# Expert loop: the transposed hidden activations are handed from TensorE through ScalarE to the down projection in two halves

A Trainium2 kernel in raw Bass, reviewed for correctness before it was run.

## The reference

~~~python
import math
import jax, jax.numpy as jnp
from jax import lax
import numpy as np
D_MODEL = 1024
BATCH = 1
SEQ = 256
DEPTH = 1
N_MEM = 256
N_HEADS_A = 8
HEAD_DIM_A = 64
WIDTH_A = N_HEADS_A * HEAD_DIM_A
DILATED_PATTERNS = ((128, 1), (512, 4), (2048, 16))
N_HEADS_B = 8
QK_NOPE_DIM = 64
QK_ROPE_DIM = 32
V_DIM_B = 64
WIDTH_B = N_HEADS_B * V_DIM_B
Q_LORA_RANK = 256
KV_LORA_RANK = 128
ROPE_THETA = 10000.0
MIX_WIDTH = WIDTH_A + WIDTH_B
IN_PROJ_WIDTH = 3 * WIDTH_A + Q_LORA_RANK + KV_LORA_RANK + QK_ROPE_DIM
NUM_BUCKETS = 32
MAX_DISTANCE = 1024
N_HEADS_MEM = 4
HEAD_DIM_MEM = D_MODEL // N_HEADS_MEM
N_EXPERTS = 32
TOP_K = 4
D_EXPERT = D_MODEL
SWIGLU_LIMIT = 7.0
SWIGLU_ALPHA = 1.702
EXPERT_BLOCK = 256
Q_BLOCK = 128
EPS = 1e-6
NEG_INF = -1e30
kernel_name = "hybrid_dilated_mla_moe_encoder"
def rmsnorm(x, g):
    xf = x.astype(jnp.float32)
    y = xf * lax.rsqrt(jnp.mean(xf * xf, axis=-1, keepdims=True) + EPS)
    return (y * g.astype(jnp.float32)).astype(x.dtype)
def rope_cos_sin(positions):
    inv_freq = ROPE_THETA ** (-jnp.arange(0, QK_ROPE_DIM, 2, dtype=jnp.float32) / QK_ROPE_DIM)
    ang = positions.astype(jnp.float32)[..., None] * inv_freq
    return jnp.cos(ang), jnp.sin(ang)
def apply_rope(x, cos, sin):
    x1, x2 = jnp.split(x.astype(jnp.float32), 2, axis=-1)
    return jnp.concatenate([x1 * cos - x2 * sin, x1 * sin + x2 * cos], axis=-1).astype(x.dtype)
def rel_bucket(rel):
    nb = NUM_BUCKETS // 2
    max_exact = nb // 2
    ret = (rel > 0).astype(jnp.int32) * nb
    n = jnp.abs(rel)
    nf = jnp.maximum(n, max_exact).astype(jnp.float32)
    large = max_exact + (jnp.log(nf / max_exact) / math.log(MAX_DISTANCE / max_exact)
                         * (nb - max_exact)).astype(jnp.int32)
    large = jnp.minimum(large, nb - 1)
    return ret + jnp.where(n < max_exact, n, large)
def dilated_attention(q, k, v, positions, rel_bias):
    b, s = q.shape[:2]
    n_blocks = s // Q_BLOCK
    scale = HEAD_DIM_A ** -0.5
    def block(i):
        q0 = i * Q_BLOCK
        qb = lax.dynamic_slice_in_dim(q, q0, Q_BLOCK, axis=1)
        qpos = lax.dynamic_slice_in_dim(positions, q0, Q_BLOCK, axis=1)
        qidx = q0 + jnp.arange(Q_BLOCK)
        outs, lses = [], []
        for window, dil in DILATED_PATTERNS:
            half = window // (2 * dil)
            offs = jnp.arange(-half, half + 1) * dil
            kidx = qidx[:, None] + offs[None, :]
            valid = (kidx >= 0) & (kidx < s)
            kidx = jnp.clip(kidx, 0, s - 1)
            kg = k[:, kidx]
            vg = v[:, kidx]
            rel = positions[:, kidx] - qpos[:, :, None]
            bias = rel_bias[rel_bucket(rel)]
            sc = (jnp.einsum('bqhd,bqkhd->bqkh', qb, kg).astype(jnp.float32) * scale
                  + bias.astype(jnp.float32))
            sc = jnp.where(valid[None, :, :, None], sc, NEG_INF)
            lse = jax.nn.logsumexp(sc, axis=2)
            p = jnp.exp(sc - lse[:, :, None, :])
            outs.append(jnp.einsum('bqkh,bqkhd->bqhd', p, vg.astype(jnp.float32)))
            lses.append(lse)
        wts = jax.nn.softmax(jnp.stack(lses, axis=0), axis=0)
        o = jnp.sum(wts[..., None] * jnp.stack(outs, axis=0), axis=0)
        return o.astype(q.dtype)
    o = lax.map(block, jnp.arange(n_blocks))
    return o.transpose(1, 0, 2, 3, 4).reshape(b, s, WIDTH_A)
def mla_attention(q_nope, q_pe, k_nope, k_pe, v):
    b, s = q_nope.shape[:2]
    nb = s // Q_BLOCK
    scale = (QK_NOPE_DIM + QK_ROPE_DIM) ** -0.5
    def to_blocks(t):
        return t.reshape(b, nb, Q_BLOCK, *t.shape[2:]).swapaxes(0, 1)
    def block(args):
        qn, qp = args
        sc = (jnp.einsum('bqhd,bkhd->bhqk', qn, k_nope)
              + jnp.einsum('bqhr,bkr->bhqk', qp, k_pe)).astype(jnp.float32) * scale
        p = jax.nn.softmax(sc, axis=-1)
        return jnp.einsum('bhqk,bkhd->bqhd', p.astype(v.dtype), v)
    o = lax.map(block, (to_blocks(q_nope), to_blocks(q_pe)))
    return o.swapaxes(0, 1).reshape(b, s, WIDTH_B)
def hybrid_mixer(xn, positions, cos, sin, w_in, g_q_a, w_q_b, g_kv_a, w_kv_b,
                 rel_bias, g_out_a, g_out_b, w_o):
    b, s, _ = xn.shape
    z = xn @ w_in
    cuts = [WIDTH_A, 2 * WIDTH_A, 3 * WIDTH_A, 3 * WIDTH_A + Q_LORA_RANK,
            3 * WIDTH_A + Q_LORA_RANK + KV_LORA_RANK]
    qa, ka, va, zq, zkv, zkpe = jnp.split(z, cuts, axis=-1)
    shp_a = (b, s, N_HEADS_A, HEAD_DIM_A)
    o_a = dilated_attention(qa.reshape(shp_a), ka.reshape(shp_a), va.reshape(shp_a),
                            positions, rel_bias)
    q = (rmsnorm(zq, g_q_a) @ w_q_b).reshape(b, s, N_HEADS_B, QK_NOPE_DIM + QK_ROPE_DIM)
    q_nope, q_pe = jnp.split(q, [QK_NOPE_DIM], axis=-1)
    q_pe = apply_rope(q_pe, cos[:, :, None, :], sin[:, :, None, :])
    kv = (rmsnorm(zkv, g_kv_a) @ w_kv_b).reshape(b, s, N_HEADS_B, QK_NOPE_DIM + V_DIM_B)
    k_nope, v_b = jnp.split(kv, [QK_NOPE_DIM], axis=-1)
    k_pe = apply_rope(zkpe, cos, sin)
    o_b = mla_attention(q_nope, q_pe, k_nope, k_pe, v_b)
    o = jnp.concatenate([rmsnorm(o_a, g_out_a), rmsnorm(o_b, g_out_b)], axis=-1)
    return o @ w_o
def memory_cross_attention(hn, mem, g_mem, w_mq, w_mkv, w_mo):
    b, s, _ = hn.shape
    m = mem.shape[1]
    q = (hn @ w_mq).reshape(b, s, N_HEADS_MEM, HEAD_DIM_MEM)
    kv = (rmsnorm(mem, g_mem) @ w_mkv).reshape(b, m, 2, N_HEADS_MEM, HEAD_DIM_MEM)
    k, v = kv[:, :, 0], kv[:, :, 1]
    sc = jnp.einsum('bqhd,bmhd->bhqm', q, k).astype(jnp.float32) * HEAD_DIM_MEM ** -0.5
    p = jax.nn.softmax(sc, axis=-1)
    o = jnp.einsum('bhqm,bmhd->bqhd', p.astype(v.dtype), v).reshape(b, s, D_MODEL)
    return o @ w_mo
def moe_ffn(hn, w_router, b_router, w_gate_up, b_gate_up, w_down, b_down):
    b, s, d = hn.shape
    t = b * s
    xt = hn.reshape(t, d)
    logits = (xt @ w_router + b_router).astype(jnp.float32)
    top_val, top_idx = lax.top_k(logits, TOP_K)
    gates = jax.nn.softmax(top_val, axis=-1)
    n_assign = t * TOP_K
    flat_e = top_idx.reshape(-1)
    order = jnp.argsort(flat_e)
    sorted_e = flat_e[order]
    sorted_tok = (order // TOP_K).astype(jnp.int32)
    counts = jnp.bincount(flat_e, length=N_EXPERTS)
    padded = ((counts + EXPERT_BLOCK - 1) // EXPERT_BLOCK) * EXPERT_BLOCK
    ends = jnp.cumsum(padded)
    pad_start = ends - padded
    start = jnp.cumsum(counts) - counts
    dest = pad_start[sorted_e] + (jnp.arange(n_assign) - start[sorted_e])
    n_blk = -(-n_assign // EXPERT_BLOCK) + N_EXPERTS
    m_pad = n_blk * EXPERT_BLOCK
    tok_buf = jnp.zeros((m_pad,), jnp.int32).at[dest].set(sorted_tok)
    gate_buf = jnp.zeros((m_pad,), xt.dtype).at[dest].set(
        gates.reshape(-1)[order].astype(xt.dtype))
    block_expert = jnp.clip(
        jnp.searchsorted(ends, jnp.arange(n_blk) * EXPERT_BLOCK, side='right'),
        0, N_EXPERTS - 1)
    def expert_block(args):
        e, tok = args
        xb = xt[tok]
        gu = xb @ w_gate_up[e] + b_gate_up[e]
        gate, up = jnp.split(gu, 2, axis=-1)
        gate = jnp.minimum(gate, SWIGLU_LIMIT)
        up = jnp.clip(up, -SWIGLU_LIMIT, SWIGLU_LIMIT)
        hmid = (up + 1.0) * (gate * jax.nn.sigmoid(SWIGLU_ALPHA * gate))
        return hmid @ w_down[e] + b_down[e]
    out = lax.map(expert_block, (block_expert, tok_buf.reshape(n_blk, EXPERT_BLOCK)))
    out = out.reshape(m_pad, d) * gate_buf[:, None]
    y = jnp.zeros((t, d), xt.dtype).at[tok_buf].add(out)
    return y.reshape(b, s, d)
def setup_inputs(seed: int = 0) -> dict:
    key = jax.random.key(seed)
    ks = jax.random.split(key, 32)
    f32 = jnp.float32
    L = DEPTH
    def nrm(k, shape, scale):
        return jax.random.normal(k, shape, f32) * scale
    def gain(k, shape):
        return 1.0 + 0.05 * jax.random.normal(k, shape, f32)
    x = nrm(ks[0], (BATCH, SEQ, D_MODEL), 1.0)
    mem = nrm(ks[1], (BATCH, N_MEM, D_MODEL), 1.0)
    positions = (jnp.arange(SEQ, dtype=jnp.int32)[None, :]
                 + jax.random.randint(ks[2], (BATCH, 1), 0, 1024, dtype=jnp.int32))
    return {
        "x": x,
        "mem": mem,
        "positions": positions,
        "g_mix": gain(ks[3], (L, D_MODEL)),
        "w_in": nrm(ks[4], (L, D_MODEL, IN_PROJ_WIDTH), D_MODEL ** -0.5),
        "g_q_a": gain(ks[5], (L, Q_LORA_RANK)),
        "w_q_b": nrm(ks[6], (L, Q_LORA_RANK, N_HEADS_B * (QK_NOPE_DIM + QK_ROPE_DIM)), Q_LORA_RANK ** -0.5),
        "g_kv_a": gain(ks[7], (L, KV_LORA_RANK)),
        "w_kv_b": nrm(ks[8], (L, KV_LORA_RANK, N_HEADS_B * (QK_NOPE_DIM + V_DIM_B)), KV_LORA_RANK ** -0.5),
        "rel_bias": nrm(ks[9], (NUM_BUCKETS, N_HEADS_A), 0.5),
        "g_out_a": gain(ks[10], (L, WIDTH_A)),
        "g_out_b": gain(ks[11], (L, WIDTH_B)),
        "w_o": nrm(ks[12], (L, MIX_WIDTH, D_MODEL), MIX_WIDTH ** -0.5),
        "g_xattn": gain(ks[13], (L, D_MODEL)),
        "g_mem": gain(ks[14], (L, D_MODEL)),
        "w_mq": nrm(ks[15], (L, D_MODEL, D_MODEL), D_MODEL ** -0.5),
        "w_mkv": nrm(ks[16], (L, D_MODEL, 2 * D_MODEL), D_MODEL ** -0.5),
        "w_mo": nrm(ks[17], (L, D_MODEL, D_MODEL), D_MODEL ** -0.5),
        "g_moe": gain(ks[18], (L, D_MODEL)),
        "w_router": nrm(ks[19], (L, D_MODEL, N_EXPERTS), D_MODEL ** -0.5),
        "b_router": nrm(ks[20], (L, N_EXPERTS), 0.01),
        "w_gate_up": nrm(ks[21], (L, N_EXPERTS, D_MODEL, 2 * D_EXPERT), D_MODEL ** -0.5),
        "b_gate_up": nrm(ks[22], (L, N_EXPERTS, 2 * D_EXPERT), 0.02),
        "w_down": nrm(ks[23], (L, N_EXPERTS, D_EXPERT, D_MODEL), D_EXPERT ** -0.5),
        "b_down": nrm(ks[24], (L, N_EXPERTS, D_MODEL), 0.02),
        "g_final": gain(ks[25], (D_MODEL,)),
    }
def reference(x, mem, positions, g_mix, w_in, g_q_a, w_q_b, g_kv_a, w_kv_b, rel_bias,
              g_out_a, g_out_b, w_o, g_xattn, g_mem, w_mq, w_mkv, w_mo, g_moe,
              w_router, b_router, w_gate_up, b_gate_up, w_down, b_down, g_final):
    cos, sin = rope_cos_sin(positions)
    h = x
    for l in range(DEPTH):
        h = h + hybrid_mixer(rmsnorm(h, g_mix[l]), positions, cos, sin, w_in[l], g_q_a[l],
                             w_q_b[l], g_kv_a[l], w_kv_b[l], rel_bias, g_out_a[l],
                             g_out_b[l], w_o[l])
        h = h + memory_cross_attention(rmsnorm(h, g_xattn[l]), mem, g_mem[l], w_mq[l],
                                       w_mkv[l], w_mo[l])
        h = h + moe_ffn(rmsnorm(h, g_moe[l]), w_router[l], b_router[l], w_gate_up[l],
                        b_gate_up[l], w_down[l], b_down[l])
    return rmsnorm(h, g_final)
_drawn_inputs = setup_inputs
def setup_inputs(seed=0):
    import zlib
    import numpy as np
    out = dict(_drawn_inputs(seed))
    spreads = {}
    factors = {'g_xattn': 3.959, 'g_mem': 2.746, 'b_gate_up': 6.829, 'b_down': 7.861, 'b_router': 3.597}
    for name, (base, spread) in spreads.items():
        noise = np.random.default_rng([zlib.crc32(name.encode()), seed]).standard_normal(out[name].shape)
        drawn = base * np.exp(spread * noise) if base else spread * noise
        out[name] = __import__('jax').numpy.asarray(drawn.astype(out[name].dtype))
    for name, factor in factors.items():
        out[name] = (out[name] * factor).astype(out[name].dtype)
    return out
~~~

## The kernel before

This version passed the check below.

Parts that the change does not touch are left out, as marked.

~~~python
import concourse.bass as bass
from concourse import mybir
from contextlib import ExitStack
import numpy as np
P = 128
D = 1024
SEQ = 256
TT = SEQ // P
KC = D // P
HEADS, DH = 8, 64
WA = HEADS * DH
QL, KVL = 256, 128
ROPE, NOPE = 32, 64
DQB = NOPE + ROPE
ZW = 3 * WA + QL + KVL + ROPE
ZN = ZW // 4
MH, MDH = 4, 256
NB = 32
NE, TOPK = 32, 4
BLK = 64
NOVF = SEQ * TOPK // BLK
NITEM = NE + NOVF
ROWS = 2
SLOT = ROWS * 2048
NGU, NDN = KC // ROWS, KC // (2 * ROWS)
NCH = NGU + NDN
NSLOT = 12
LEAD = 2
PAIRED = range(7, 27)
QUARTERED = (NSLOT, NSLOT + NGU, NSLOT + NCH)
LAST_UP, LAST_DOWN = (NE - 1) * NCH + NGU - 1, NE * NCH - 1
EPS = 1e-6
NORMS = ("x", "mem", "z", "o", "h", "h2", "f")
MEANS = {"x": 1, "mem": 2, "z": 3, "o": 4, "h": 5, "h2": 6, "f": 8}
SCALES = {"x": 1, "z": 2, "h": 3, "h2": 4, "f": 6}
BIG = 4096.0
LIMIT, ALPHA = 7.0, 1.702
PATTERNS = ((128, 1), (512, 4), (2048, 16))
LARGE = (8, 15, 27, 50, 91, 166, 305, 559)
FROM = list(range(8)) + list(LARGE)
ORDER = list(range(15, 0, -1)) + [0] + list(range(17, 32))
STEPS = [-1e9] + [1 - FROM[b + 1] for b in range(14, 0, -1)] + [0] + [FROM[b - 16] for b in range(17, 32)]
C_ID = 0
C_UP = C_ID + P
C_IOTA = C_UP + P
C_EXP = C_IOTA + SEQ
C_STEP = C_EXP + NE
C_FREQ = C_STEP + 1
C_MOD = C_FREQ + ROPE // 2
C_ITEM = C_MOD + NE
C_END = C_ITEM + NITEM
G_MIX, G_X, G_MEM, G_MOE, G_OUT, G_QA, G_KVA = 0, 8, 16, 24, 32, 40, 42
G_END = 43
FRONT = 64
EXTRA = 512
# ... lines 56 to 71 left out
def encoder_kernel(nc, x, xT, mem, pos, pos_col, posk, consts, log_counts, w_in, w_q_b, w_kv_b, rel_cur, rel_prev, w_o,
# ... lines 73 to 76 left out
    ALU = mybir.AluOpType
    ACT = mybir.ActivationFunctionType
    X = mybir.AxisListType.X
    ctx = ExitStack()
    with ctx:
        def sb(name, cols, dt=f32):
            return ctx.enter_context(nc.sbuf_tensor(name, [P, cols], dt))
# ... lines 84 to 152 left out
        xgT = gate_s = col_area(0, 512)
        hT = sig_s = col_area(512, 512)
        o_s = col_area(1024, 512)
        xg_s = col_area(1536, 512)
# ... lines 157 to 175 left out
        NL = 4
        NPAIR, NSET = HEADS, 3
# ... lines 178 to 188 left out
        quad = ctx.enter_context(nc.psum_tensor("quad", [P, 2048], f32))
        bank = [quad[:, 512 * i:512 * (i + 1)] for i in range(4)]
        y_banks = ctx.enter_context(nc.psum_tensor("y_banks", [P, 2048], f32))
        bank += [y_banks[:, 512 * i:512 * (i + 1)] for i in range(4)]
        score_banks = quad[:, :].rearrange("p (j g t k) -> p j g t k", j=2, g=2, t=TT)
        names = """
# ... lines 195 to 204 left out
            xg_copied xgT_mm mask_ready rank_mm gate_in gate_e gates_ready gtT_mm gtT_ready counts_ready
            chunks_used parts_used gathered xg_ready scattered hid_mm hid_ready out_copied gsel_mm gsel_ready
            pick_ready bsel_ready gtok_ready gate_ready sig_ready up_ready gu_ready hmid_ready bgu_ready
            y_done f_sq f_scaled fin_pool fin_ready
        """.split()
        S = {n: ctx.enter_context(nc.semaphore(n)) for n in names}
        ld_eighth = [ctx.enter_context(nc.semaphore(f"ld_eighth{k}")) for k in range(KC)]
        ld_mkv = [ctx.enter_context(nc.semaphore(f"ld_mkv{k}")) for k in range(KC)]
        ld_tail = {LAST_UP: ld_eighth[0:4], LAST_DOWN: ld_eighth[4:8]}
        ld_slot = [ctx.enter_context(nc.semaphore(f"ld_slot{i}")) for i in range(NSLOT)]
# ... lines 215 to 238 left out
        NU = 2 * HEADS * TT
# ... lines 240 to 248 left out
        WO_BANKS = (0, 1, 2, 3, 6, 4, 5, 7)
# ... lines 250 to 363 left out
        def _(act):
# ... lines 365 to 390 left out
            for i in range(0, 8, 2):
                act.wait_ge(S["z_mm"], i + 1)
                act.activation(z[:, i // 4, (i % 4) * ZN:(i % 4 + 1) * ZN], bank[i][:, 0:ZN], ACT.Copy,
                               scale=stats_of["x"][3][:, i // 4:i // 4 + 1]).then_inc(S["z_act"], 1)
            act.wait_ge(S["z_act"], 4)
# ... lines 396 to 402 left out
            def mem_keys(j, b):
                act.wait_ge(S["kT_mm"], j + 1)
                act.activation(kT_mem[:, 2 * j:2 * j + 2, :], spl(bank[b][:, :], 2), ACT.Copy).then_inc(S["kT_ready"], 1)
            def mem_values_out(j, b):
                act.wait_ge(S["v_mm"], j + 1)
                t, n = divmod(j, 2)
                act.activation(v_mem[:, t, n * 512:(n + 1) * 512], bank[b][:, :], ACT.Copy).then_inc(S["v_ready"], 1)
            mem_keys(0, 6)
            mem_keys(1, 7)
            act.wait_ge(S["rs_ready"], SCALES["z"])
            for j in range(4):
                act.wait_ge(S["qb_mm"], j + 1)
                t, n = divmod(j, 2)
                act.activation(qb[:, t, n * 384:(n + 1) * 384], bank[j][:, 0:384], ACT.Copy,
                               scale=stats_of["z"][3][:, t:t + 1]).then_inc(S["qb_ready"], 1)
            for j in range(2):
                act.wait_ge(S["aT_mm"], j + 1)
                act.activation(qT_a[:, 2 * j:2 * j + 2, :], spl(bank[j][:, :], 2), ACT.Copy,
                               scale=-DH ** -0.5).then_inc(S["qTa_ready"], 1)
            mem_keys(2, 4)
            mem_keys(3, 5)
            mem_values_out(0, 6)
            mem_values_out(1, 7)
            for j in range(4):
                act.wait_ge(S["q96_mm"], j + 1)
                act.activation(qT96[0:DQB, 2 * j:2 * j + 2, :], spl(bank[j][0:DQB, :], 2), ACT.Copy,
                               scale=DQB ** -0.5).then_inc(S["q96_ready"], 1)
            for j in range(4):
                act.wait_ge(S["k96_mm"], j + 1)
                act.activation(kT96[0:DQB, 2 * j:2 * j + 2, :], spl(bank[4 + j][0:DQB, :], 2), ACT.Copy).then_inc(S["k96_ready"], 1)
            def exponentials(c):
                act.wait_ge(S["s_read"], c + 1)
                if c >= 4:
                    act.wait_ge(S["pT_mm"], c - 2)
                for g in range(2):
                    for t in range(TT):
                        u = 4 * c + 2 * g + t
                        src = score[c % NSET][:, g, t, :] if c < 4 else score_banks[:, c % 2, g, t, :]
                        ins = act.activation(score[c % NSET][:, g, t, :], src, ACT.Exp, bias=nmax[:, u:u + 1],
                                             scale=-1.0 if c < 4 else 1.0, accum_out=den[:, u:u + 1])
                ins.then_inc(S["e_ready"], 1)
            def transposed(c):
                act.wait_ge(S["pT_mm"], c + 1)
                if c >= 2:
                    act.wait_ge(S["pv_mm"], c - 1)
                act.activation(probT[:, c % 2, 0, :, :], spl(bank[4][:, :], 2), ACT.Copy).then_inc(S["pT_act"], 1)
            def pair_out(c):
                act.wait_ge(S["pv_mm"], c + 1)
                o = bank[6][:, 0:SEQ]
                act.activation(oT[:, c, :], o, ACT.Copy, scale=gain[:, G_OUT + c:G_OUT + c + 1]).then_inc(S["oT_ready"], 1)
                dst = square_s[:, c % 2, :] if c % 4 else square_sum[:, c // 4, :]
                if c >= 2 and (c - 2) % 4:
                    act.wait_ge(S["oss_pool"], sums_through(c - 2))
                act.activation(dst, o, ACT.Square).then_inc(S["osq_ready"], 1)
            for i in range(NPAIR + 3):
                if i < NPAIR:
                    exponentials(i)
                if i in (1, 3):
                    mem_values_out(i // 2 + 2, 7)
                if 2 <= i < NPAIR + 2:
                    transposed(i - 2)
                if i >= 3:
                    pair_out(i - 3)
            fetch_table(0, ACT.Sqrt)
            root("o", 4)
            for t in range(TT):
                act.wait_ge(S["h_ready"], 4 * t + 4)
                act.activation(square_early[:, t * D:(t + 1) * D], h[:, t, :], ACT.Square,
                               accum_out=stats_of["h"][0][:, t:t + 1]).then_inc(S["h_sq"], 1)
            root("h", 2)
            fetch_table(1, ACT.Exp)
            for j in range(4):
                act.wait_ge(S["qm_mm"], j + 1)
                act.activation(qT_m[:, 2 * j:2 * j + 2, :], spl(bank[4 + j][:, :], 2), ACT.Copy,
                               scale=MDH ** -0.5).then_inc(S["qm_ready"], 1)
            def mem_transposed(v):
                act.wait_ge(S["pmT_mm"], v + 1)
                if v >= 2:
                    act.wait_ge(S["om_mm"], v - 1)
                act.activation(probT_m[:, v % 2, :, :], spl(bank[2 + v % 2][:, :], 2), ACT.Copy).then_inc(S["pmT_ready"], 1)
            def mem_out(v):
                act.wait_ge(S["om_mm"], v + 1)
                act.activation(oT_m[:, 2 * v:2 * v + 2, :], spl(bank[4 + v % 2][:, :], 2), ACT.Copy).then_inc(S["om_ready"], 1)
            act.wait_ge(S["rs_ready"], SCALES["h"])
            for u in range(MH * TT):
                act.wait_ge(S["mmax_ready"], u + 1)
                if u >= NL:
                    act.wait_ge(S["pmT_mm"], (u - NL) // TT + 1)
                act.activation(prob_m[:, u % NL, :], bank[(0, 1, 6, 7)[u % 4]][:, 0:SEQ], ACT.Exp, bias=nm8[:, u:u + 1],
                               scale=stats_of["h"][3][:, u % TT:u % TT + 1],
                               accum_out=dn8[:, u:u + 1]).then_inc(S["em_ready"], 1)
                if u % TT == 1 and u >= 3:
                    mem_transposed(u // TT - 1)
                if u == 7:
                    mem_out(0)
            mem_transposed(MH - 1)
            for v in range(1, MH):
                mem_out(v)
            fetch_table(2, ACT.Sqrt)
            def half_squared(t, n):
                act.wait_ge(S["h2_ready"], 2 * t + n + 1)
                act.activation(square_late[n], h[:, t, n * 512:(n + 1) * 512], ACT.Square, scale=D ** -0.5,
                               accum_out=stats_of["h2"][0][:, 2 * t + n:2 * t + n + 1]).then_inc(S["h2_sq"], 1)
            def token_root(t):
                act.wait_ge(S["ms_ready"], MEANS["h2"] + t)
                act.activation(stats_of["h2"][2][:, t:t + 1], stats_of["h2"][1][:, t:t + 1], ACT.Sqrt).then_inc(S["root_ready"], 1)
            for t in range(TT):
                half_squared(t, 0)
                half_squared(t, 1)
                token_root(t)
            def gathered_copy(w):
                act.wait_ge(S["gathered"], w + 1)
                act.activation(xg_s, bank[2][:, :], ACT.Copy).then_inc(S["xg_copied"], 1)
            act.wait_ge(S["gate_in"], 1)
            for t in range(TT):
                act.activation(eg[:, t, :], top[:, t, 0:TOPK], ACT.Exp, bias=nmax0[:, t:t + 1],
                               accum_out=esum[:, t:t + 1])
                act.activation(ex[:, t, :], lg[:, t, :], ACT.Exp, bias=nmax0[:, t:t + 1]).then_inc(S["gate_e"], 1)
            gathered_copy(0)
            act.wait_ge(S["gtT_mm"], 1)
            act.activation(gT, bank[2][0:NE, 0:SEQ], ACT.Copy).then_inc(S["gtT_ready"], 1)
            act.wait_ge(S["counts_ready"], 1)
            items = act.value_load(items_i[0:1, :], min_val=NE, max_val=NITEM - 1)
            with act.Fori(0, items) as w:
                act.wait_ge(S["gate_ready"], w + 1)
                act.activation(sig_s, gate_s, ACT.Sigmoid, scale=ALPHA).then_inc(S["sig_ready"], 1)
                gathered_copy(w + 1)
                act.wait_ge(S["hid_mm"], w + 1)
                act.activation(hT, bank[2][:, :], ACT.Copy).then_inc(S["hid_ready"], 1)
                act.wait_ge(S["chunks_used"], w * NCH + NCH)
                act.wait_ge(S["scattered"], w + 1)
                act.activation(o_s, bank[3][:, :], ACT.Copy).then_inc(S["out_copied"], 1)
                act.wait_ge(S["gsel_mm"], w + 1)
                act.activation(gsel, bank[2][:, 0:TT * P], ACT.Copy).then_inc(S["gsel_ready"], 1)
            fetch_table(4, ACT.Sqrt)
            ss, ms, y0, rs = stats_of["f"]
            act.wait_ge(S["y_done"], 1)
            act.activation(spare[:, 0:512], bank[4][:, :], ACT.Square, scale=D ** -0.5,
                           accum_out=ss[:, 0:1]).then_inc(S["f_sq"], 1)
            act.wait_ge(S["y_done"], 2)
            act.activation(col_area(0, D), y_banks[:, D:2 * D], ACT.Square, scale=D ** -0.5,
                           accum_out=ss[:, 2:3]).then_inc(S["f_sq"], 1)
            root("f", 2)
            act.wait_ge(S["rs_ready"], SCALES["f"])
            act.activation(h[:, 0, 512:D], bank[5][:, :], ACT.Copy, scale=rs[:, 0:1]).then_inc(S["f_scaled"], 1)
        @block.gpsimd
        def _(pool):
            for c in range(NPAIR):
                if c % 4:
                    pool.wait_ge(S["osq_ready"], c + 1)
                    if c % 4 > 1:
                        pool.wait_ge(S["oss_pool"], sums_through(c - 1))
                    pool.tensor_tensor(square_sum[:, c // 4, :], square_sum[:, c // 4, :], square_s[:, c % 2, :],
                                       ALU.add).then_inc(S["oss_pool"], 1)
            pool.wait_ge(S["wm_mm"], 5)
            pool.memset(o_s, 0.0).then_inc(S["out_copied"], 1)
            pool.memset(gsel, 0.0).then_inc(S["gsel_ready"], 1)
            pool.wait_ge(S["ld_wr"], 32)
            pool.wait_ge(S["f_scaled"], 1)
            pool.tensor_tensor(h[:, 0, 512:D], h[:, 0, 512:D], g_row[:, 512:D], ALU.mult).then_inc(S["fin_pool"], 1)
        @block.vector
        def _(dve):
            links = [0]
            def link(ins):
                links[0] += 1
                ins.then_inc(S["vec_chain"], 1)
                dve.wait_ge(S["vec_chain"], links[0])
            def mean_square(of, n, width):
                ss, ms = stats_of[of][0][:, 0:n], stats_of[of][1][:, 0:n]
                dve.tensor_scalar(ms, ss, 1.0 / width, EPS, ALU.mult, ALU.add).then_inc(S["ms_ready"], 1)
            def refine(of, n):
                ms, y0, rs = (a[:, 0:n] for a in stats_of[of][1:4])
                nw = nwt[:, 0:n]
                dve.wait_ge(S["root_ready"], MEANS[of])
                link(dve.reciprocal(y0, y0))
                link(dve.tensor_tensor(nw, ms, y0, ALU.mult))
                link(dve.tensor_tensor(nw, nw, y0, ALU.mult))
                link(dve.tensor_scalar(nw, nw, -0.5, 1.5, ALU.mult, ALU.add))
                link(dve.tensor_tensor(rs, nw, y0, ALU.mult))
                return rs
            def with_gain(dst, src, col, n, m):
                return dve.tensor_tensor(dst, src, over(gain[:, col:col + n].unsqueeze(2), [P, n, m]), ALU.mult)
            def gained(dst, mm, ready, col, banks, tiles=range(TT)):
                for i in [2 * t + b for t in tiles for b in range(2)]:
                    t, b = divmod(i, 2)
                    dve.wait_ge(mm, i + 1)
                    with_gain(dst[:, 4 * b:4 * b + 4, t * P:(t + 1) * P], spl(bank[banks[i]][:, :], 4),
                              col + 4 * b, 4, P).then_inc(ready, 1)
            dve.memset(warm, 0.0).then_inc(S["warm_ready"], 1)
            dve.wait_ge(S["ld_first"], 16)
            for k in range(KC):
                if k == 1:
                    dve.wait_ge(S["ld_xT_lo"], 16)
                if k == KC // 2:
                    dve.wait_ge(S["ld_xT_hi"], 16)
                dve.tensor_scalar(nT[:, k, :], nT[:, k, :], gain[:, G_MIX + k:G_MIX + k + 1], None, ALU.mult).then_inc(S["xT_ready"], 1)
            dve.wait_ge(S["x_sq"], 2)
            mean_square("x", 2, D)
            dve.wait_ge(S["ld_cst"], 32)
            dve.wait_ge(S["ld_small"], 96)
            dve.tensor_copy(poscol[:, :], poscol_i[:, :])
            dve.tensor_copy(posrow[:, :], posrow_i[:, :])
            link(dve.tensor_copy(posk_f[:, :], posk_i[:, :]))
            def bucket_steps(half_no):
                n = SEQ // 8
                keys = posk_f[:, half_no * n:(half_no + 1) * n]
                dve.scalar_tensor_tensor(steps[half_no], over(keys.unsqueeze(2), [P, n, SEQ]), cst[:, C_STEP:C_STEP + 1],
                                         over(posrow[:, :].unsqueeze(1), [P, n, SEQ]), ALU.subtract,
                                         ALU.is_ge).then_inc(S["steps_ready"], 1)
            rs = refine("x", 2)
            dve.tensor_copy(mark[:, 3:4], rs[:, 0:1]).then_inc(S["rs_ready"], 1)
            ang, red, cnt_t = trig[:, 64:96], trig[:, 96:128], trig[:, 128:160]
            half = ROPE // 2
            for t in range(TT):
                link(dve.tensor_scalar(ang[:, t * half:(t + 1) * half], cst[:, C_FREQ:C_FREQ + half],
                                       poscol[:, t:t + 1], None, ALU.mult))
            magic = 12582912.0
            link(dve.tensor_scalar(cnt_t, ang, float(1 / (2 * np.pi)), magic, ALU.mult, ALU.add))
            link(dve.tensor_scalar(cnt_t, cnt_t, -magic, None, ALU.add))
            c1 = 6.28125
            c2 = float(np.float32(np.round((2 * np.pi - c1) * 2 ** 21) / 2 ** 21))
            c3 = float(2 * np.pi - c1 - c2)
            for c in (c1, c2, c3):
                link(dve.scalar_tensor_tensor(ang, cnt_t, -c, ang, ALU.mult, ALU.add))
            link(dve.tensor_scalar(ang, ang, 3.1415925, -3.1415925, ALU.min, ALU.max))
            link(dve.tensor_scalar(red, ang, -1.0, None, ALU.mult))
            link(dve.tensor_tensor(red, red, ang, ALU.max))
            dve.tensor_scalar(red, red, -1.0, float(np.pi / 2), ALU.mult, ALU.add).then_inc(S["trig_in"], 1)
            link(dve.tensor_tensor(relc[:, :], relp[:, :], relc[:, :], ALU.subtract))
            for j in range(3):
                link(dve.tensor_copy(delta[:, :, j], relc[:, :]))
                if j < 2:
                    link(dve.tensor_tensor(relc[:, :], relc[:, :], delta[:, :, j], ALU.subtract))
            link(dve.memset(delta4[:, :], 0.0))
            for g in range(4):
                link(dve.tensor_copy(delta4[NB * g:NB * (g + 1), 24 * g:24 * (g + 1)],
                                     delta[NB * g:NB * (g + 1), :, :].rearrange("p h s -> p (h s)")))
            link(dve.memset(one[:, :], 1.0))
            link(dve.tensor_copy(up_bf[:, :], cst[:, C_UP:C_UP + P]))
            dve.memset(ones_bf, 1.0).then_inc(S["ones_ready"], 1)
            bucket_steps(0)
            dve.wait_ge(S["mem_sq"], 2)
            mean_square("mem", 2, D)
            rs = refine("mem", 2)
            for t in range(TT):
                dve.tensor_scalar(v_mem[:, t, :], v_mem[:, t, :], rs[:, t:t + 1], None, ALU.mult).then_inc(S["memn_ready"], 1)
            for i in range(1, 8, 2):
                dve.wait_ge(S["z_mm"], i + 1)
                dve.tensor_scalar(z[:, i // 4, (i % 4) * ZN:(i % 4 + 1) * ZN], bank[i][:, 0:ZN],
                                  stats_of["x"][3][:, i // 4:i // 4 + 1], None, ALU.mult).then_inc(S["z_vec"], 1)
            gained(nT, S["mT_mm"], S["mT_ready"], G_MEM, (0, 1, 2, 3))
            dve.wait_ge(S["zT_mm"], 1)
            with_gain(znT[:, 0:2, :], spl(bank[4][:, :], 2), G_QA, 2, SEQ).then_inc(S["zT_ready"], 1)
            with_gain(znT[:, 2:3, :], spl(bank[5][:, 0:SEQ], 1), G_KVA, 1, SEQ).then_inc(S["zT_ready"], 1)
# ... lines 657 to 949 left out
        def _(pe):
# ... lines 951 to 1210 left out
            def mem_values(hd):
                pe.wait_ge(S["pmT_ready"], hd + 1)
                if hd >= 2:
                    pe.wait_ge(S["om_ready"], hd - 1)
                for j in range(2):
                    for m in range(TT):
                        c = 2 * hd + j
                        ins = mm(bank[4 + hd % 2][:, j * SEQ:(j + 1) * SEQ], v_mem[:, m, c * P:(c + 1) * P],
                                 probT_m[:, hd % 2, m, :], start=(m == 0), stop=(m == TT - 1))
                ins.then_inc(S["om_mm"], 1)
            mem_scores(0)
            mem_scores(1)
            for hd in range(MH):
                if hd + 1 < MH:
                    mem_scores(2 * hd + 2)
                    mem_scores(2 * hd + 3)
                mem_probs(hd)
                if hd >= 1:
                    mem_values(hd - 1)
            mem_values(MH - 1)
            pe.wait_ge(S["om_ready"], MH)
            pe.wait_ge(S["ld_wmo"], 16)
            def memory_out(j, ks):
                t, n = divmod(j, 2)
                for k in ks:
                    ins = mm(bank[(0, 1, 6, 7)[j]][:, :], oT_m[:, k, t * P:(t + 1) * P],
                             wmo[:, k, n * 512:(n + 1) * 512], start=(k == 0), stop=(k == KC - 1))
                return ins
            def columns(t, b):
                pe.wait_ge(S["h2_ready"], 2 * t + b + 1)
                for c in range(4 * b, 4 * b + 4):
                    ins = pe.transpose(bank[2 + 2 * t + b][:, c % 4 * P:(c % 4 + 1) * P], h[:, t, c * P:(c + 1) * P], ident)
                ins.then_inc(S["h3T_mm"], 1)
            def router(t, b):
                pe.wait_ge(S["h3T_ready"], 2 * t + b + 1)
                for k in range(4 * b, 4 * b + 4):
                    ins = mm(bank[t][:, 0:NE], h3T[t][:, k, :], wr[:, k, :], start=(k == 0), stop=(k == KC - 1))
                return ins
            def residual_in(t, n):
                pe.wait_ge(S["h2_ready"], 2 * t + n + 1)
                mm(bank[4 + 2 * t + n][:, :], ident, h[:, t, n * 512:(n + 1) * 512], start=True, stop=False,
                   skip_group_check=True)
            for j in range(3):
                memory_out(j, range(KC)).then_inc(S["wm_mm"], 1)
            columns(0, 0)
            columns(0, 1)
            memory_out(3, range(0, 4)).then_inc(S["wm_mm"], 1)
            columns(1, 0)
            pe.wait_ge(S["ld_wr"], 16)
            router(0, 0)
            router(0, 1).then_inc(S["rt_mm"], 1)
            memory_out(3, range(4, KC)).then_inc(S["wm_mm"], 1)
            router(1, 0)
            columns(1, 1)
            residual_in(0, 0)
            router(1, 1).then_inc(S["rt_mm"], 1)
            residual_in(1, 0)
            residual_in(0, 1)
            pe.wait_ge(S["ones_ready"], 1)
            pe.wait_ge(S["mask_ready"], 1)
            mm(bank[3][:, 0:32], up_bf[:, :], mask_bf[:, 0, :], start=True, stop=True)
            pe.wait_ge(S["mask_ready"], 2)
            mm(bank[3][:, 32:64], ones_bf[:, :], mask_bf[:, 0, :], start=True, stop=False)
            mm(bank[3][:, 32:64], up_bf[:, :], mask_bf[:, 1, :], start=False, stop=True)
            mm(bank[3][:, 64:96], ones_bf[:, :], mask_bf[:, 0, :], start=True, stop=False)
            mm(bank[3][:, 64:96], ones_bf[:, :], mask_bf[:, 1, :], start=False, stop=True).then_inc(S["rank_mm"], 1)
            def gather(first=False):
                for t in range(TT):
                    if first:
                        pe.wait_ge(S["pick_ready"], t + 1)
                    for n in range(2):
                        ins = mm(bank[2][n * BLK:(n + 1) * BLK, :], pick[:, t, :], h[:, t, n * 512:(n + 1) * 512],
                                 start=(t == 0), stop=(t == TT - 1))
                ins.then_inc(S["gathered"], 1)
            def gathered_columns(w):
                pe.wait_ge(S["xg_copied"], w + 1)
                for c in range(4):
                    ins = pe.transpose(bank[3][:, c * P:(c + 1) * P], xg_s[:, c * P:(c + 1) * P], ident)
                ins.then_inc(S["xgT_mm"], 1)
            def scatter(tiles=range(TT), last=False):
                for t in tiles:
                    for n in range(2):
                        lo = n * BLK
                        ins = mm(bank[4 + 2 * t + n][:, :], gsel[lo:lo + BLK, t * P:(t + 1) * P], o_s[lo:lo + BLK, :],
                                 start=False, stop=last, skip_group_check=True)
                return ins
            def biases(w):
                pe.wait_ge(S["bsel_ready"], w + 1)
                for n in range(4):
                    lo = n % 2 * BLK
                    mm(bank[n // 2][lo:lo + BLK, :], bsel[0:96, :], bgu[0:96, n * 512:(n + 1) * 512], start=True, stop=False)
            def chunk_in(j):
                if pair_second(j):
                    j -= 1
                if j not in ld_tail:
                    pe.wait_ge(ld_slot[j % NSLOT], 16 * (loads_before(j) + pieces(j)))
            def quarter_in(j, q):
                if j in ld_tail:
                    pe.wait_ge(ld_tail[j][q], 32)
            def item(w, j):
                pe.wait_ge(S["xg_ready"], w + 1)
                for k in range(KC):
                    if k == 2:
                        pe.wait_ge(S["xg_ready"], w + 2)
                    if k % ROWS == 0:
                        chunk_in(j + k // ROWS)
                    for n in range(4):
                        if n % 2 == 0:
                            quarter_in(j + k // ROWS, k % ROWS * 2 + n // 2)
                        lo = n % 2 * BLK
                        ins = mm(bank[n // 2][lo:lo + BLK, :], xgT[:, k % 4 * P + k // 4 * BLK:k % 4 * P + k // 4 * BLK + BLK],
                                 up_rows(j, k)[:, n * 512:(n + 1) * 512], start=False, stop=(k == KC - 1))
                        if j < LEAD * NCH and n % 2 and 2 * k + n // 2 < 3:
                            ins.then_inc(S["parts_used"], 1)
                    if k % ROWS == ROWS - 1:
                        ins.then_inc(S["chunks_used"], 1)
                pe.wait_ge(S["gsel_ready"], w + 1)
                pe.wait_ge(S["pick_ready"], w * TT + 2 * TT)
                gather()
                pe.wait_ge(S["out_copied"], w + 1)
                scatter().then_inc(S["scattered"], 1)
                gathered_columns(w + 1)
                pe.wait_ge(S["hmid_ready"], w + 1)
                for c in range(4):
                    ins = pe.transpose(bank[2][:, c * P:(c + 1) * P], h_s[:, c * P:(c + 1) * P], ident)
                ins.then_inc(S["hid_mm"], 1)
                biases(w + 1)
                pe.wait_ge(S["xg_ready"], w + 3)
                pe.wait_ge(S["hid_ready"], w + 1)
                for f in range(KC):
                    if f % (2 * ROWS) == 0:
                        chunk_in(j + NGU + f // (2 * ROWS))
                    quarter_in(j + NGU + f // (2 * ROWS), f % (2 * ROWS))
                    lhs = hT[:, f % 4 * P + f // 4 * BLK:f % 4 * P + f // 4 * BLK + BLK]
                    for n in range(2):
                        ins = mm(bank[3][n * BLK:(n + 1) * BLK, :], lhs,
                                 down_rows(j, f)[:, n * 512:(n + 1) * 512], start=(f == 0), stop=(f == KC - 1))
                    if j < LEAD * NCH and f < 2 * ROWS - 1:
                        ins.then_inc(S["parts_used"], 1)
                    if f % (2 * ROWS) == 2 * ROWS - 1:
                        ins.then_inc(S["chunks_used"], 1)
                pe.wait_ge(S["gtok_ready"], w + 1)
                for t in range(TT):
                    ins = pe.transpose(bank[2][:, t * P:(t + 1) * P], gtok[:, t, :, :].rearrange("p n s -> p (n s)"), ident)
                ins.then_inc(S["gsel_mm"], 1)
            def end_of(e):
                return pe.value_load(end_i[0:1, e:e + 1], min_val=1, max_val=NITEM - 1)
            residual_in(1, 1)
            gather(first=True)
            pe.wait_ge(S["counts_ready"], 1)
            first = pe.value_load(first_i[0:1, :], min_val=1, max_val=NITEM - 1)
            gathered_columns(0)
            pe.wait_ge(S["gates_ready"], 2)
            for t in range(TT):
                ins = pe.transpose(bank[2][0:NE, t * P:(t + 1) * P], gates_e[:, t, :], ident)
            ins.then_inc(S["gtT_mm"], 1)
            biases(0)
            pe.wait_ge(S["gtT_ready"], 1)
            with pe.Fori(0, first) as w:
                item(w, 0)
            def down_biases():
                pe.wait_ge(S["gtT_ready"], 1)
                pe.wait_ge(S["ld_late"], 64)
                for t in range(TT):
                    for n in range(2):
                        ins = mm(bank[4 + 2 * t + n][:, :], gT[:, t * P:(t + 1) * P], bdn[:, n * 512:(n + 1) * 512],
                                 start=False, stop=False, skip_group_check=True)
            pe.wait_ge(S["ends_ready"], 1)
            for e in range(1, NE):
                if e == NE // 2:
                    down_biases()
                with pe.Fori(end_of(e - 1), end_of(e)) as w:
                    item(w, e * NCH)
            items = end_of(NE - 1)
            pe.wait_ge(S["out_copied"], items + 1)
            pe.wait_ge(S["gsel_ready"], items + 1)
            for t in range(TT):
                scatter((t,), last=True).then_inc(S["y_done"], 1)
def kernel(x, mem, positions, g_mix, w_in, g_q_a, w_q_b, g_kv_a, w_kv_b, rel_bias, g_out_a, g_out_b, w_o,
           g_xattn, g_mem, w_mq, w_mkv, w_mo, g_moe, w_router, b_router, w_gate_up, b_gate_up, w_down,
           b_down, g_final):
    import concourse.bacc as bacc
    from concourse.bass_utils import run_bass_kernel_spmd
    def cols(g):
        return np.asarray(g).reshape(-1, P).T
    def by_partition(w, chunks):
        w = np.asarray(w)
        return w.reshape(NE, chunks, -1, P, w.shape[-1]).transpose(0, 1, 3, 2, 4).reshape(NE, chunks, P, -1)
    def by_column(a):
        return a.T.reshape(KC, P, SEQ).transpose(1, 0, 2).reshape(P, KC * SEQ)
    pos = np.ascontiguousarray(np.asarray(positions)[0])
    rel = np.asarray(rel_bias)
    rel_cur = np.concatenate([rel[ORDER], rel[:1]])
    rel_prev = np.concatenate([np.zeros((1, HEADS), rel.dtype), rel[ORDER]])
    consts, log_counts = shape_constants()
    gains = np.concatenate([cols(g_mix), cols(g_xattn), cols(g_mem), cols(g_moe), cols(g_out_a),
                            cols(g_out_b), cols(g_q_a), cols(g_kv_a)], axis=1)
    ins = {
        "x": np.asarray(x)[0], "xT": np.concatenate([gains, by_column(np.asarray(x)[0])], axis=1), "mem": np.asarray(mem)[0], "pos": pos, "pos_col": pos.reshape(TT, P).T,
        "posk": np.repeat(pos.reshape(SEQ // 4, 4).T, NB, axis=0),
        "consts": consts, "log_counts": log_counts,
        "w_in": w_in[0], "w_q_b": w_q_b[0], "w_kv_b": w_kv_b[0],
        "rel_cur": np.tile(rel_cur, (P // NB, 1)), "rel_prev": np.tile(rel_prev, (P // NB, 1)),
        "w_o": w_o[0], "w_mq": w_mq[0], "w_mkv": w_mkv[0], "w_mo": w_mo[0],
        "w_router": w_router[0], "b_router": b_router[0], "w_gate_up": by_partition(w_gate_up[0], NGU // 2),
        "b_gate_up": b_gate_up[0], "w_down": by_partition(w_down[0], NDN // 2), "b_down": b_down[0], "g_final": g_final,
    }
    nc = bacc.Bacc("TRN2", target_bir_lowering=False, num_devices=1, dynamic_dma_scratch_size=1024)
    arrays, args = {}, []
    for name, a in ins.items():
        a = np.ascontiguousarray(a)
        arrays[f"in_{name}"] = a
        args.append(nc.dram_tensor(f"in_{name}", a.shape, mybir.dt.from_np(a.dtype), kind="ExternalInput").ap())
    args.append(nc.dram_tensor("out", (SEQ, D), mybir.dt.float32, kind="ExternalOutput").ap())
    encoder_kernel(nc, *args)
    r = run_bass_kernel_spmd(nc, [arrays], core_ids=[0])
    return r.results[0]["out"].reshape(1, SEQ, D)
~~~

## The change

Each trip of the expert loop transposes `h_s` into `bank[2]`, copies the result to `hT`, and uses `hT` as the stationary operand of the down projection. The change signals `hid_mm` after every second transpose, so ScalarE can copy the first 256 columns while TensorE transposes the rest. TensorE can then start the down projection's `f` = 0 and 1 on the first half and wait for the second only at `f` = 2. The aim is to shorten the chain from `hmid_ready` to the first down matmul.

~~~diff
--- before.py
+++ after.py
@@ -526,10 +526,11 @@
             with act.Fori(0, items) as w:
                 act.wait_ge(S["gate_ready"], w + 1)
                 act.activation(sig_s, gate_s, ACT.Sigmoid, scale=ALPHA).then_inc(S["sig_ready"], 1)
                 gathered_copy(w + 1)
-                act.wait_ge(S["hid_mm"], w + 1)
-                act.activation(hT, bank[2][:, :], ACT.Copy).then_inc(S["hid_ready"], 1)
+                for i in range(2):
+                    act.wait_ge(S["hid_mm"], w * 2 + (i + 1))
+                    act.activation(hT[:, 256 * i:256 * (i + 1)], bank[2][:, 256 * i:256 * (i + 1)], ACT.Copy).then_inc(S["hid_ready"], 1)
                 act.wait_ge(S["chunks_used"], w * NCH + NCH)
                 act.wait_ge(S["scattered"], w + 1)
                 act.activation(o_s, bank[3][:, :], ACT.Copy).then_inc(S["out_copied"], 1)
                 act.wait_ge(S["gsel_mm"], w + 1)
@@ -1332,13 +1333,15 @@
                 gathered_columns(w + 1)
                 pe.wait_ge(S["hmid_ready"], w + 1)
                 for c in range(4):
                     ins = pe.transpose(bank[2][:, c * P:(c + 1) * P], h_s[:, c * P:(c + 1) * P], ident)
-                ins.then_inc(S["hid_mm"], 1)
+                    if c % 2:
+                        ins.then_inc(S["hid_mm"], 1)
                 biases(w + 1)
                 pe.wait_ge(S["xg_ready"], w + 3)
-                pe.wait_ge(S["hid_ready"], w + 1)
                 for f in range(KC):
+                    if f in (0, 2):
+                        pe.wait_ge(S["hid_ready"], w * 2 + (f // 2 + 1))
                     if f % (2 * ROWS) == 0:
                         chunk_in(j + NGU + f // (2 * ROWS))
                     quarter_in(j + NGU + f // (2 * ROWS), f % (2 * ROWS))
                     lhs = hT[:, f % 4 * P + f // 4 * BLK:f % 4 * P + f // 4 * BLK + BLK]
~~~

## The check

The check is the build for the chip, then a run in the instruction-level simulator with its race detector on. The run must end, and the outputs must be finite and agree with the reference within bounds. The ways it can end:

A. it passes
B. a data race: two accesses to the same memory (SBUF, PSUM or DRAM) that nothing orders, a PSUM bank conflict among them
C. a semaphore race: a wait that different increments can meet, or an increment or clear that is not ordered with a wait and can change what the wait sees
D. deadlock or hang: instructions wait on each other for ever, whether the build finds the cycle, the simulator stops, or the run times out
E. NaN or inf turns up in an output or on the way
F. wrong values: finite, but they differ from the reference by more than the check allows
G. a read of memory that was never written or still holds another tile's data, or an access out of bounds
H. the build refuses the kernel: no space, an operand or instruction that the hardware rules do not allow, or a check of the builder such as low-precision accumulation
I. the chip stops the program with an error

## The review, before the run

**`bank[2]` between TensorE and ScalarE (least trust).** `bank[2]` is `quad[:, 1024:1536]`. That is 512 fp32 per partition, exactly one 2 KiB bank.

Transposes `c` = 0..3 write columns 0:128, 128:256, 256:384 and 384:512 on all 128 partitions. The old code incremented `hid_mm` after `c` = 3, so the ScalarE copy followed every write of the bank.

The new code increments at `if c % 2:`, that is at `c` = 1 and `c` = 3. ScalarE passes `act.wait_ge(S["hid_mm"], w * 2 + (i + 1))` with `i` = 0 once `c` = 1 completes, and reads `bank[2][:, 0:256]`. TensorE waits for nothing between `c` = 1 and `c` = 2, so it goes straight on writing columns 256:512 of the same bank.

The ScalarE read and transposes 2 and 3 are unordered. Their bytes are disjoint, but bank and partitions are the same. The Trainium skill's PSUM page says that a TensorE write and a ScalarE read in one bank and 32-partition quadrant collide even at different columns, and that guards must go by bank. All four quadrants are shared here.

The overlap is the purpose of the edit, so no other line closes it. The wait on `hid_ready` at `f == 0` comes after all four transposes have been issued, so it does not help. The second copy, `i` = 1, follows `c` = 3 and is safe.

The visible parts of the old kernel signal a bank only when its group of writes is complete: `h3T_mm`, `xgT_mm`, `gathered`, `gsel_mm`, `pmT_mm`. No visible read that passed before sets a precedent for this overlap.

**Counts.** `hid_mm` rises by two per trip. ScalarE waits for 2w+1 and 2w+2. `hid_ready` also rises by two, and TensorE waits for 2w+1 at `f` = 0 and 2w+2 at `f` = 2. TensorE's `w` runs on across the expert loops through `pe.Fori(end_of(e - 1), end_of(e))`, so it agrees with ScalarE's `w`. With at most 47 items the semaphores reach 94. Each has one incrementing engine, and neither wait can be met by the wrong increment.

**Halves against columns of `hT`.** `lhs` starts at `f % 4 * P + f // 4 * BLK`.
- `f` = 0, 1 read columns 0:64 and 128:192, in the first half.
- `f` = 2, 3 read 256:320 and 384:448, in the second half.
- `f` = 4..7 come after both waits.

Every read is covered.

**Reuse of `hT`, which is also `sig_s`.** The first copy overwrites `sig_s` after `hid_mm` reaches 2w+1. That implies TensorE passed `hmid_ready` at w+1, so VectorE's use of the sigmoid is over, as before. The last trip's down matmuls precede these transposes in TensorE's order. The next sigmoid still follows `act.wait_ge(S["chunks_used"], w * NCH + NCH)`.

**Later use of `bank[2]`.** The `gsel_mm` transposes follow `f` = 2, which waits for both copies. The next `gather()` waits for `gsel_ready`. Both are safe.

**`h_s`.** ScalarE now writes half of `hT` while transposes 2 and 3 still read `h_s`. The definition of `h_s` is not shown. It would matter only if it shared bytes with `hT`, and no visible line says so.

**Other waiters.** VectorE and the DMA code are partly hidden. An unchanged wait on `hid_mm` or `hid_ready` there would become weaker. VectorE's next write of `h_s` can be ordered through `chunks_used` instead, so this is a lesser suspicion.

**Deadlock.** TensorE issues all four transposes without waiting for a copy, and ScalarE needs only those. There is no cycle.

**Values and build.** Dtypes, total copied region and arithmetic are unchanged. Clearing written-bits at a transpose does not clear data, and the old code already read four such transposes from one bank. `w * 2 + (i + 1)` has the same form as waits already built, such as `w * NCH + NCH`.

What remains is whether the check flags disjoint columns of one bank as a conflict. The hardware rule says it is one, and the accesses are unordered on every trip.

A 0.22, B 0.71, C 0.02, D 0.01, E 0.005, F 0.01, G 0.01, H 0.01, I 0.005

Forecast: B

## The result

The version failed with a data race.

~~~text
PsumBankConflict: PSUM bank conflict (core 0): Activation READ(quad) and the earlier PE WRITE(quad) both use PSUM bank 2, partitions 0-31, and nothing orders them: the earlier instruction is PE instruction #809 and engine Activation is only synchronized with PE instructions through #807. Two engines may not access one 2048-byte PSUM bank within the same 32-partition quadrant at the same time, reads included and whether or not their bytes overlap (here partitions 0-127 on PE and 0-127 on Activation): the bank is one single-ported RAM per partition and the hardware does not arbitrate. On trn2 the NEFF runs to completion and NRT reports TRAINIUM_NC_ERROR_TYPE_PSUM_COLLISION (NRT_EXEC_COMPLETED_WITH_ERR, code 1004), a colliding read can return corrupted data and a colliding Activation or DVE write is mostly dropped; measured for every pairing of a PE write, an Activation read or write and a DVE read or write in one block, clean across quadrants and across banks. Order the two with a semaphore wait, or put them on different banks. (neuron-cc's scheduler fences such pairs, in a pass concourse does not run; Tile serializes the accesses to each PSUM bank.)
Prior Instruction I-3146 :  PE Matmult out=[dt.float32@quad_set+1408:[[2048, 128], [1, 128]]] in=[dt.float32@cst_set:[[641, 128], [1, 128]], dt.float32@work_set+4544:[[4672, 128], [1, 128]]] start_tensor_calc=True stop_tensor_calc=True is_transpose=True tile_size=(128, 128) tile_position=(0, 0)  update:S[hid_mm]++1
Current Instruction I-1257 : ACT Activation wait:S[hid_mm]>=R[Activation_tmp_1254] out=[dt.float32@work_set+576:[[4672, 128], [1, 256]]] in=[dt.float32@quad_set+1024:[[2048, 128], [1, 256]], 0, 1, 0] func=ActivationFunctionType.Copy  update:S[hid_ready]++1
~~~

## The repair

A later version passed the same check. Against the failing version:

~~~diff
--- before.py
+++ after.py
@@ -521,20 +521,20 @@
             gathered_copy(0)
             act.wait_ge(S["gtT_mm"], 1)
             act.activation(gT, bank[2][0:NE, 0:SEQ], ACT.Copy).then_inc(S["gtT_ready"], 1)
             act.wait_ge(S["counts_ready"], 1)
             items = act.value_load(items_i[0:1, :], min_val=NE, max_val=NITEM - 1)
             with act.Fori(0, items) as w:
                 act.wait_ge(S["gate_ready"], w + 1)
                 act.activation(sig_s, gate_s, ACT.Sigmoid, scale=ALPHA).then_inc(S["sig_ready"], 1)
                 gathered_copy(w + 1)
+                act.wait_ge(S["hid_mm"], w + 1)
                 for i in range(2):
-                    act.wait_ge(S["hid_mm"], w * 2 + (i + 1))
                     act.activation(hT[:, 256 * i:256 * (i + 1)], bank[2][:, 256 * i:256 * (i + 1)], ACT.Copy).then_inc(S["hid_ready"], 1)
                 act.wait_ge(S["chunks_used"], w * NCH + NCH)
                 act.wait_ge(S["scattered"], w + 1)
                 act.activation(o_s, bank[3][:, :], ACT.Copy).then_inc(S["out_copied"], 1)
                 act.wait_ge(S["gsel_mm"], w + 1)
                 act.activation(gsel, bank[2][:, 0:TT * P], ACT.Copy).then_inc(S["gsel_ready"], 1)
             fetch_table(4, ACT.Sqrt)
             ss, ms, y0, rs = stats_of["f"]
             act.wait_ge(S["y_done"], 1)
@@ -1328,20 +1328,19 @@
                 pe.wait_ge(S["gsel_ready"], w + 1)
                 pe.wait_ge(S["pick_ready"], w * TT + 2 * TT)
                 gather()
                 pe.wait_ge(S["out_copied"], w + 1)
                 scatter().then_inc(S["scattered"], 1)
                 gathered_columns(w + 1)
                 pe.wait_ge(S["hmid_ready"], w + 1)
                 for c in range(4):
                     ins = pe.transpose(bank[2][:, c * P:(c + 1) * P], h_s[:, c * P:(c + 1) * P], ident)
-                    if c % 2:
-                        ins.then_inc(S["hid_mm"], 1)
+                ins.then_inc(S["hid_mm"], 1)
                 biases(w + 1)
                 pe.wait_ge(S["xg_ready"], w + 3)
                 for f in range(KC):
                     if f in (0, 2):
                         pe.wait_ge(S["hid_ready"], w * 2 + (f // 2 + 1))
                     if f % (2 * ROWS) == 0:
                         chunk_in(j + NGU + f // (2 * ROWS))
                     quarter_in(j + NGU + f // (2 * ROWS), f % (2 * ROWS))
                     lhs = hT[:, f % 4 * P + f // 4 * BLK:f % 4 * P + f // 4 * BLK + BLK]
~~~

## Which parts matter

Each of these was run through the same check:

- only the part of the repair at lines 530 to 531 (from `for i in range(2):`) of the failing version: failed with a data race, as before
- only the part of the repair at lines 1337 to 1338 (from `if c % 2:`) of the failing version: deadlocked ("DeadlockException: Deadlock detected! / simulate(): machine quiescent with 41 timeline(s) still parked — deadlock: /   core 0 I-1261: parked on SemWait { wait: SyncWait { sync_type: semaphore, id: 205, ant_name: Some("hid_mm"), wait_mode: sem_ge_reg, wait_value: None, wait_reg: Some("Activation_tmp_1258") }, receive_overhead_ns: 8 }")

## Why

`bank[2]` is `quad[:, 1024:1536]`, one 2 KiB PSUM bank. In each trip of `item`, TensorE runs four transposes of `h_s` into it. Transpose `c` writes columns `c * P:(c + 1) * P` on all 128 partitions.

The faulty lines are these two on TensorE:

`if c % 2:`
`    ins.then_inc(S["hid_mm"], 1)`

with ScalarE's wait inside the `i` loop, `act.wait_ge(S["hid_mm"], w * 2 + (i + 1))`. When `c` = 1 completes, `hid_mm` reaches 2w+1 and ScalarE may read `bank[2][:, 0:256]`. No wait stands on TensorE between `c` = 1 and `c` = 2, so transposes 2 and 3 write columns 256:512 of the same bank with nothing ordering them against that read.

The report agrees with this:
- The ScalarE read is at `quad_set+1024`, 256 columns, so it is the copy for `i` = 0.
- The TensorE write is at `quad_set+1408`. 1408 - 1024 = 384, so it is transpose `c` = 3, and it also carries the second `hid_mm` increment.
- ScalarE is synchronized through PE #807 and the write is #809. Counting back one instruction per transpose, #807 is `c` = 1 and #808 is `c` = 2. Transpose 2 is therefore unordered as well, though the report names only the later write.

The columns do not overlap. The rule is per bank and 32-partition quadrant, and both engines use partitions 0-127. The copy for `i` = 1 waits for `c` = 3 and is safe.

The repair has two parts that need each other. TensorE increments `hid_mm` once, after the `c` loop. ScalarE waits once, `act.wait_ge(S["hid_mm"], w + 1)`, before both copies. All four writes then precede either read, so this is a cure by real ordering and does not merely silence the check.

The runs of parts show that neither half suffices.

**ScalarE part alone: data race.** `hid_mm` still rises by two per trip while ScalarE waits for w+1. In trip 0 that is 1, met by `c` = 1. For w >= 1, w+1 is at most 2w, which earlier trips have already supplied. The new wait orders even less than before. Which pair that run named is not printed.

**TensorE part alone: deadlock.** `hid_mm` now rises by one per trip, while ScalarE waits for 2w+1 and then 2w+2.
- TensorE's order in trip 0 is: four transposes, the single increment, `biases`, the `hid_ready` wait at `f` = 0, the `hid_ready` wait at `f` = 2, and only then trip 1.
- ScalarE's order in trip 0 is: wait for 1, first copy, wait for 2, second copy.
- ScalarE's wait for 2 needs the transposes of trip 1. TensorE cannot reach them, because its wait at `f` = 2 needs `hid_ready` to be 2, which only the second copy supplies.

The report shows an ACT instruction, I-1261, parked on `hid_mm`. That TensorE's opposite wait is the one at `f` = 2 is read from the code. The printed extract does not list it.

The rest of the original change is not at fault and stays. The copy is still split in two, `hid_ready` still rises by two, and TensorE still waits at `f` = 0 and `f` = 2. While the second copy reads `bank[2]`, the matmuls for `f` = 0 and 1 write `bank[3]`, a different bank. The next visible TensorE writes to `bank[2]`, the `gsel_mm` transposes, come after both `hid_ready` waits.

The evidence does not settle how much time the remaining split saves.

## On a chip

It could do harm on trn2. The Trainium skill's "PSUM — Partial Sum Buffer" page says a TensorE write and a ScalarE read in the same bank and quadrant at the same time raise PSUM_COLLISION (status 1004) and mostly give the reader wrong data, even at disjoint columns; the tool message names the same error whether or not the bytes overlap, and says that a colliding read can return corrupted data. Whether the two accesses meet in time in a given execution was not run, but nothing in the code keeps them apart.

## The review in hindsight

The review was right, and named the exact pair. The deciding step was: "The ScalarE read and transposes 2 and 3 are unordered. Their bytes are disjoint, but bank and partitions are the same." It reached this by mapping `bank[2]` to one bank, placing the increment at `c` = 1, and finding no TensorE wait before `c` = 2. It also ruled out the `hid_ready` wait at `f == 0` as protection, because that wait comes after all four transposes.

One supporting sentence was looser than the code allows: "The visible parts of the old kernel signal a bank only when its group of writes is complete". The visible line `memory_out(3, range(0, 4)).then_inc(S["wm_mm"], 1)` increments in the middle of the accumulation group in `bank[7]`, though what waits for that count is not printed. For `pmT_mm` only ScalarE's waits are printed, while the increment is in lines left out. Neither point bears on the forecast, since the argument stands on the bank rule alone.

## What to carry to other kernels

When a PSUM handoff is split into halves so that a reader can start early, check banks and quadrants, not columns: if both halves share a bank and a 32-partition quadrant, no write there may be left unordered against another engine's read, whichever columns each touches. Where the copies out in halves follow all the writes, as in the repaired version, check too which bank the consumer's matmuls write, and that the next write to the copied bank waits for both copies. When the number of increments per trip changes, change the increments and the waits together: here one side alone still raced and the other side alone deadlocked.
